# A change to a kernel

A Trainium2 kernel in raw Bass. Each change is traced through the code before it is run; then its result is given, and at the end why.

## The inputs

From the reference program:

~~~python
D_MODEL = 1024
BATCH = 1
SEQ = 2048
DEPTH = 1
DEC_BATCH = 1
DEC_SEQ = 64
PAST_LEN = 1024
CHUNK = 64
D_MIX = D_MODEL
D_CONV = D_MIX // 2
CONV_GROUPS = 8
CONV_W = 3
D_GLA = D_MIX - D_CONV
N_HEADS = 4
HEAD_V = D_GLA // N_HEADS
HEAD_K = HEAD_V // 2
D_QK = N_HEADS * HEAD_K
GATE_RANK = 16
GATE_TAU = 16.0
D_FF = 2816
FFN_CONV_W = 3
EPS = 1e-6
D_IN_PROJ = 3 * D_CONV + 2 * D_QK + D_GLA + GATE_RANK + D_GLA
SPLITS = list(np.cumsum([D_CONV, D_CONV, D_CONV, D_QK, D_QK, D_GLA, GATE_RANK])[:].tolist())
kernel_name = "hybrid_conv_gla_streaming_encoder_step"
_drawn_inputs = setup_inputs
def setup_inputs(seed: int = 0) -> dict:
    key = jax.random.key(seed)
    ks = jax.random.split(key, 20)
    f32 = jnp.float32
    nrm = lambda k, s, sc: jax.random.normal(k, s, f32) * sc
    return {
        "x_prompt": nrm(ks[0], (BATCH, SEQ, D_MODEL), 1.0),
        "x_sample": nrm(ks[1], (DEC_BATCH, DEC_SEQ, D_MODEL), 1.0),
        "state_conv": nrm(ks[2], (DEPTH, DEC_BATCH, CONV_W - 1, D_CONV), 1.0),
        "state_gla": nrm(ks[3], (DEPTH, DEC_BATCH, N_HEADS, HEAD_K, HEAD_V), 1.0),
        "state_ffn_conv": nrm(ks[4], (DEPTH, DEC_BATCH, FFN_CONV_W - 1, 2 * D_FF), 1.0),
        "w_in": nrm(ks[5], (DEPTH, D_MODEL, D_IN_PROJ), D_MODEL ** -0.5),
        "w_alpha": nrm(ks[6], (DEPTH, GATE_RANK, D_QK), GATE_RANK ** -0.5),
        "b_alpha": nrm(ks[7], (DEPTH, D_QK), 0.01),
        "conv_w": nrm(ks[8], (DEPTH, CONV_W, D_CONV), CONV_W ** -0.5),
        "g_conv": 1.0 + nrm(ks[9], (DEPTH, D_CONV), 0.02),
        "g_gla": 1.0 + nrm(ks[10], (DEPTH, HEAD_V), 0.02),
        "w_out": nrm(ks[11], (DEPTH, D_MIX, D_MODEL), D_MIX ** -0.5),
        "norm1": 1.0 + nrm(ks[12], (DEPTH, D_MODEL), 0.02),
        "norm2": 1.0 + nrm(ks[13], (DEPTH, D_MODEL), 0.02),
        "w_up": nrm(ks[14], (DEPTH, D_MODEL, 2 * D_FF), D_MODEL ** -0.5),
        "ffn_conv_w": nrm(ks[15], (DEPTH, FFN_CONV_W, 2 * D_FF), FFN_CONV_W ** -0.5),
        "w_down": nrm(ks[16], (DEPTH, D_FF, D_MODEL), D_FF ** -0.5),
        "final_norm": 1.0 + nrm(ks[17], (D_MODEL,), 0.02),
    }
def setup_inputs(seed=0):
    import zlib
    import numpy as np
    out = dict(_drawn_inputs(seed))
    spreads = {}
    factors = {'b_alpha': 8.0, 'g_conv': 4.526, 'g_gla': 6.947, 'norm2': 2.73, 'final_norm': 2.863}
    for name, (base, spread) in spreads.items():
        noise = np.random.default_rng([zlib.crc32(name.encode()), seed]).standard_normal(out[name].shape)
        drawn = base * np.exp(spread * noise) if base else spread * noise
        out[name] = __import__('jax').numpy.asarray(drawn.astype(out[name].dtype))
    for name, factor in factors.items():
        out[name] = (out[name] * factor).astype(out[name].dtype)
    return out
~~~

## The kernel

This version passes the check below. Parts that the changes do not touch are left out, as marked.

~~~python
from contextlib import ExitStack
import concourse.bass as bass
from concourse import mybir
F32 = mybir.dt.float32
F32R = mybir.dt.float32r
U32 = mybir.dt.uint32
ACT = mybir.ActivationFunctionType
ALU = mybir.AluOpType
P = 128
D = 1024
KT = D // P
SEQ = 2048
DEC = 64
D_CONV = 512
CJ = D_CONV // P
HEADS = 4
HK = 64
HV = 128
RANK = 16
TAU = 16.0
D_FF = 2816
NF = D_FF // P
# ... lines 23 to 27 left out
C_V = C_K + HEADS * HK
C_GR = C_V + HEADS * HV
C_R = C_GR + RANK
NB = 3
# ... lines 32 to 34 left out
TILES = [6, 6, 5]
NCOL = [768, 768, 580]
HALF = [384, 384, 290]
CHUNKS = [[(0, h), (h, h)] for h in HALF]
Z_CHUNKS = [[(0, 256), (256, 512)], [(0, 256), (256, 512)], [(0, 256), (256, 324)]]
WMAX = 768
CMAX = 384
# ... lines 42 to 44 left out
PIECES = [{2: [(0, 128)], 4: [(128, 128)], 6: [(256, 128)]},
# ... lines 46 to 55 left out
NP = 7
# ... lines 57 to 62 stand in the diff
LAST_HEAD_SHARE = [0, 0, 0, 2, 2, 2, 2]
# ... lines 64 to 70 left out
    return next(c for c, (c0, n) in enumerate(CHUNKS[b]) if col < c0 + n)
# ... lines 72 to 74 left out
    c0, n = chunk
# ... lines 76 to 78 left out
def is_last(f):
    return isinstance(f, int) and f == NF - 1
# ... lines 81 to 95 left out
def wait(eng, sem, value):
    if isinstance(value, int) and value <= 0:
        return
    eng.wait_ge(sem, value)
def build(nc, x_prompt, x_sample, state_conv, state_gla, state_ffn, w_in, w_alpha, b_alpha, conv_w,
          g_conv, g_gla, w_out, norm1, norm2, w_up, ffn_conv_w, w_down, final_norm,
          y_prompt, y_sample, conv_prompt, gla_prompt, ffn_prompt, conv_sample, gla_sample, ffn_sample):
    with ExitStack() as ctx:
        def sem(name):
            return ctx.enter_context(nc.semaphore(name))
        def place(name, at, shape, dt=F32):
            size = 4
            for n in shape[1:]:
                size *= n
            return nc.alloc_sbuf_tensor_at(name, shape, dt, offset=at), -(-(at + size) // 32) * 32
        at = -(-nc.sbuf_base // 32) * 32
        gain, at = place("gain", at, [P, D])
        ident, at = place("ident", at, [P, P])
        params, at = place("params", at, [P, 12, 2 * NF])
        ffn_half, at = place("ffn_half", at, [P, 2, 2, 2 * NF])
        ffn_tail, at = place("ffn_tail", at, [P, 2, 2 * NF])
        ffn_tail_s, at = place("ffn_tail_s", at, [P, 2, 2 * NF])
        conv_tail, at = place("conv_tail", at, [P, 2, CJ])
        conv_tail_s, at = place("conv_tail_s", at, [P, 2, CJ])
        eps_t, at = place("eps_t", at, [P, 1])
        ssq, at = place("ssq", at, [P, 8])
        msq, at = place("msq", at, [P, 8])
        rstd, at = place("rstd", at, [P, 8])
        decay, at = place("decay", at, [P, 2, 2])
# ... lines 125 to 134 stand in the diff
        raw, at = place("raw", at, [P, SLOTS, D])
        gla_y_at = at
        gla_y, at = place("gla_y", gla_y_at, [P, HEADS, WMAX])
        conv_y, at = place("conv_y", at, [P, CJ, WMAX])
        raw_gr, _ = place("raw_gr", at - 4 * KT * RANK, [P, KT, RANK])
        rows, _ = place("rows", gla_y_at, [2 * NF, 12, P])
        xs_b, _ = place("xs_b", gla_y_at + 16 * WMAX, [P, 4, WMAX])
        xs_last, _ = place("xs_last", gla_y_at, [P, 4, WMAX])
        xo, x_end = place("xo", x_at, [P, NP, 2, 4 * CMAX], F32R)
        xo_raw, _ = place("xo_raw", x_at, [P, NP, 2, 4 * CMAX])
# ... lines 145 to 147 left out
        resid, then = place("resid", at, [P, max(TILES), D])
# ... lines 149 to 151 left out
        at = then
        a_at = at
        conv_u, at = place("conv_u", a_at, [P, 2 + WMAX])
        rs_conv, _ = place("rs_conv", a_at, [P, WMAX])
        squares, at = place("squares", a_at, [P, D])
        t_at = at
        gate_in, at = place("gate_in", t_at, [2 * RANK, WMAX])
        lg, at = place("lg", at, [P, 2 * P])
        soft, at = place("soft", at, [P, 2 * P])
        b_cum, at = place("b_cum", at, [P, 2, P])
        q_exp, at = place("q_exp", at, [P, 2, 2, P])
        k_exp, at = place("k_exp", at, [P, 2, P])
        k_end, at = place("k_end", at, [P, 2, P])
        k_end_t, at = place("k_end_t", at, [P, HEADS, 2, HK])
        att, at = place("att", at, [P, HEADS, P])
        o_sq, t_end = place("o_sq", at, [P, HEADS, P])
        x_in, at = place("x_in", t_at, [P, NX, D])
        conv_sq, _ = place("conv_sq", at, [P, CJ, CMAX])
        x_n, at = place("x_n", at, [P, 2, D])
        at = max(at, t_end)
        tst, at = place("tst", at, [P, 4, 4, CMAX])
        tri, at = place("tri", at, [P, P])
        ones, at = place("ones", at, [P, P])
        gla_s, at = place("gla_s", at, [P, 2, HV])
        gla_s_smp, at = place("gla_s_smp", at, [P, 2, HV])
        w_al, at = place("w_al", at, [2 * RANK, 2 * P])
        w_gr, at = place("w_gr", at, [P, KT, 2 * RANK], F32R)
        b_al, a_end = place("b_al", at, [P, 2 * P])
        up_u, at = place("up_u", a_at, [P, 2, 2 + WMAX])
        up_y, at = place("up_y", at, [P, 2, WMAX])
        y_n, at = place("y_n", at, [P, 2, D])
        wd_raw, at = place("wd_raw", at, [P, D])
        wd_hi, at = place("wd_hi", at, [P, 2, D], F32R)
        wd_lo, at = place("wd_lo", at, [P, 2, D], F32R)
        hid_hi, at = place("hid_hi", at, [P, 2, WMAX], F32R)
        hid_lo, at = place("hid_lo", at, [P, 2, WMAX], F32R)
        tails_out, _ = place("tails_out", a_at, [2 * NF, 8, P])
        assert at <= a_end
        wu_raw, at = place("wu_raw", a_end, [P, 4, 512])
        wu_sum, at = place("wu_sum", at, [P, 4, 512])
        gain_2, _ = place("gain_2", at - 4 * D, [P, D])
        xs_a, _ = place("xs_a", a_end, [P, 4, WMAX])
        squares_2, _ = place("squares_2", x_at, [P, D])
# ... lines 195 to 201 stand in the diff
        lo_ready = [sem(f"lo_ready{s}") for s in range(SLOTS)]
        rows_zero, rows_ready, consts_ready, small_ready = sem("rows_zero"), sem("rows_ready"), sem("consts_ready"), sem("small_ready")
        rows_turned, params_ready = sem("rows_turned"), sem("params_ready")
        gain_ready, gain_2_ready = sem("gain_ready"), sem("gain_2_ready")
        gr_loaded, gr_high, gr_ready = sem("gr_loaded"), sem("gr_high"), sem("gr_ready")
        stored = [sem("stored0"), sem("stored1")]
        states_stored = sem("states_stored")
        tails_turned, tails_ready = sem("tails_turned"), sem("tails_ready")
        mid_stored, ops_stored, sums_stored = sem("mid_stored"), sem("ops_stored"), sem("sums_stored")
        gap_zero, x_sums = sem("gap_zero"), sem("x_sums")
# ... lines 212 to 214 left out
            def wait(self, eng, name, value):
                if self.base[name] + value > 0:
                    eng.wait_ge(self.sems[name], self.base[name] + value)
# ... lines 218 to 223 left out
                        "turned": 2 * tiles, "hi": 2 * tiles, "lo": 2 * tiles}
# ... lines 225 to 260 left out
        mix_sems = {name: sem(f"mix_{name}") for name in mix_counts(0)}
        first = [Norm(b, 0) for b in range(NB)]
        second = [Norm(b, 1) for b in range(NB)]
        final = [Norm(b, 2) for b in range(NB)]
        mixes = [Counts(mix_sems, {name: sum(mix_counts(blk)[name] for blk in range(b)) for name in mix_sems})
                 for b in range(NB)]
        up_done = sem("up_done")
        r1_read, c11_read = sem("r1_read"), sem("c11_read")
# ... lines 269 to 276 stand in the diff
        xo_high, xo_low_v, xo_low_p = sem("xo_high"), sem("xo_low_v"), sem("xo_low_p")
        resid_ready = [sem("resid_ready0"), sem("resid_ready1")]
        DOWN_BEFORE = [sum(2 * TILES[blk] * NF for blk in range(b)) for b in range(NB)]
# ... lines 280 to 301 left out
        def units(b):
            def v_unit(slot):
                src = w_in[0, 2 * slot * P:2 * (slot + 1) * P, C_V:C_V + HEADS * HV].rearrange("(k p) c -> p k c", p=P)
# ... lines 305 to 326 left out
        def load_unit(sp, unit):
            src, s, n = unit
# ... lines 329 to 333 left out
        def high_unit(act, unit, used=None):
            _, s, n = unit
# ... lines 336 to 339 left out
        def low_unit(pool, unit):
            _, s, n = unit
# ... lines 342 to 346 left out
        def mix_events(b):
            groups = [(j, m, c) for j in range(CJ) for m in range(3) for c in range(len(CHUNKS[b]))]
            steps = [(s, t) for t in range(TILES[b]) for s in ("XYZ" if tile_cols(b, t)[1] == P else "XZ")]
# ... lines 350 to 359 left out
        def low_part(eng, n, c0, w):
            return eng.tensor_tensor(xt_lo[:, HEADS + n, c0:c0 + w], gla_y[:, n, c0:c0 + w],
                                     xt_hi[:, HEADS + n, c0:c0 + w].bitcast(F32), ALU.subtract)
        def down_before(b, f):
            return DOWN_BEFORE[b] + f * (2 * TILES[b])
        def before(b, f, n):
# ... lines 366 to 371 stand in the diff
            return sum((TILES[blk] + 1 - t % 2) // 2 for blk in range(b)) + t // 2
        def tap_cols(b):
            return BTS[b] if b < NB - 1 else BTS[b] + GAP + DEC
        def wu_source(i):
            tile, n = (wu_raw, A_RAW[i]) if i in A_RAW else (wu_sum, A_SUM[i])
            return tile[:, n, :]
        def up_load(b, f):
            return [w_up_v[:, :, bass.ds(m * D_FF + f * P, P)] for m in range(2)]
# ... lines 380 to 385 left out
        def _(sp):
            def load_gain(src):
                sp.dma_start(gain[:, :], src.partition_broadcast(P)).then_inc(gain_ready, 16)
            def load_parameters():
                sp.wait_ge(rows_zero, 1)
                with nc.allow_non_contiguous_dma(reason="small parameters"):
# ... lines 392 to 397 left out
                    sp.dma_start(rows[0:CJ, G_CONV, :], g_conv[0].rearrange("(f p) -> f p", p=P)).then_inc(rows_ready, 16)
# ... lines 399 to 413 stand in the diff
            def store_result(b, t):
                final[b].wait(sp, "scaled", t + 1)
                m = tile_cols(b, t)[1]
                sp.dma_start(y_rows(b, t), y_n[0:m, t % 2, :]).then_inc(stored[t % 2], 16)
            for b in range(NB):
                mix, n1, n2 = mixes[b], first[b], second[b]
                prep = units(b)
                nt, c = TILES[b], HALF[b]
                def load_x(i, blk):
                    t = FIRST_ORDER[blk][i]
                    m = tile_cols(blk, t)[1]
                    sp.dma_start(x_in[0:m, i % NX, :], x_rows(blk, t)).then_inc(first_sems[f"loaded{i % NX}"], 16)
# ... lines 426 to 428 left out
                for t in range(0 if b else nt):
                    n1.wait(sp, "scaled", t - NX + 1)
# ... lines 431 to 495 left out
                for j, t in enumerate(LAST_ORDER[b]):
                    if b + 1 < NB and NX + j < TILES[b + 1]:
                        first[b + 1].wait(sp, "scaled", j + 1)
# ... lines 499 to 502 left out
                if b == NB - 1:
                    mix.wait(sp, "out_done", 8 * nt)
                    n2.wait(sp, "squared", nt)
                    for i in range(3, 5):
                        load_x_op(0, i)
# ... lines 508 to 553 stand in the diff
                    store_result(b - 1, t)
                    if t < TILES[b]:
                        load_resid(b, t)
            for b in range(NB):
                last = b == NB - 1
# ... lines 559 to 566 stand in the diff
                    sp.wait_ge(tails_ready, 2)
# ... lines 568 to 575 left out
            for par in range(2):
                sp.wait_ge(stored[par], 16 * sum((nt + 1 - par) // 2 for nt in TILES))
        @block.gpsimd
        def _(pool):
# ... lines 580 to 593 left out
            for b in range(NB):
                mix, n1, n2 = mixes[b], first[b], second[b]
# ... lines 596 to 631 left out
                for n in range(CJ):
                    mix.wait(pool, "y_hi", len(head_parts(b)) + n + 1)
                    mix.inc(pool.tensor_tensor(xt_lo[:, n, 0:ncol], conv_y[:, n, 0:ncol],
                                               xt_hi[:, n, 0:ncol].bitcast(F32), ALU.subtract), "y_lo")
# ... lines 636 to 638 left out
                if b == NB - 1:
                    mix.wait(pool, "y_lo", HEADS - 2 + CJ)
                    mix.wait(pool, "y_lo_first", 2 * nch)
# ... lines 642 to 652 stand in the diff
                pool.wait_ge(xo_high, NP * b + i + 1)
                v = [t[:, XO_AT[i], n, :].rearrange("p (k c) -> p k c", k=4)[:, :, 0:c] for t, n in ((xo, 1), (xo_raw, 1), (xo, 0))]
                for k in range(4):
                    last = pool.tensor_tensor(v[0][:, k], v[1][:, k], v[2][:, k].bitcast(F32), ALU.subtract)
                last.then_inc(xo_low_p, 1)
            def low_hidden(b, f, par):
# ... lines 659 to 667 left out
            def low_down(g, par):
                pool.wait_ge(wd_high, g + 1)
                for r in (slice(0, 512), slice(512, 1024)):
                    last = pool.tensor_tensor(wd_lo[:, par, r], wd_raw[:, r], wd_hi[:, par, r].bitcast(F32), ALU.subtract)
                last.then_inc(wd_low, 1)
# ... lines 673 to 699 stand in the diff
            for b in range(NB):
                last = b == NB - 1
                ffn_step(b, 0, 0)
                ffn_step(b, 1, 1)
                ffn_loop(pool, lambda f, d: ffn_step(b, f, d))
                ffn_step(b, NF - 2, 0)
# ... lines 706 to 708 left out
        def _(act):
# ... lines 710 to 716 left out
            def norm_copy(norm, i, b, t, halves):
                c0, m = tile_cols(b, t)
                for h in range(2):
                    norm.wait(act, "turned", 2 * i + h + 1)
# ... lines 721 to 723 left out
            def first_rstd(b, i):
                m = tile_cols(b, FIRST_ORDER[b][i])[1]
                first[b].wait(act, "scaled", i - 1 if b == 0 else 0)
                first[b].wait(act, f"loaded{i % NX}", 16 * (i // NX + 1))
                norm_rstd(first[b], i, m, x_in[0:m, i % NX, :], squares[0:m, :])
            def first_high(b, i):
# ... lines 730 to 742 stand in the diff
                v = [t[:, XO_AT[i], n, :].rearrange("p (k c) -> p k c", k=4)[:, :, 0:c] for t, n in ((xo, 0), (xo_raw, 1))]
                act.activation(v[0], v[1], ACT.Copy).then_inc(xo_high, 1)
# ... lines 745 to 751 left out
            def earlier_rows(b, m, f):
# ... lines 753 to 755 left out
                if b == NB - 1:
                    n = 2 + BTS[b]
                    act.activation(up_u[:, m, n:n + GAP], at_column(params[:, FFN_PREV:FFN_PREV + 2], col), ACT.Copy).then_inc(gap_rows, 1)
# ... lines 759 to 773 left out
            def high_hidden(b, f, par):
                g = b * NF + f
                act.wait_ge(gated, g + 1)
                prev = before(b, f, 1)
                if prev:
                    wait(act, down_done, down_before(*prev))
                n = BTS[b]
# ... lines 781 to 786 stand in the diff
                final[b].wait(act, "scaled", t - 1)
# ... lines 788 to 790 left out
            for b in range(NB):
                mix, n1, n2 = mixes[b], first[b], second[b]
# ... lines 793 to 796 left out
                def read_group(g):
# ... lines 798 to 800 left out
                    src = ps[:, g % 4, 0:w]
# ... lines 802 to 900 left out
                for ev in mix_events(b):
                    if ev[0] == "G":
                        _, j, m, c = ev
# ... lines 904 to 916 left out
                    more = t + 1 < nt
# ... lines 918 to 962 left out
                for j in range(nt + 2):
                    if j < nt:
                        m = tile_cols(b, order[j])[1]
                        n2.wait(act, "scaled", j - 1)
# ... lines 967 to 970 left out
                    if j == nt and nxt:
                        for i in (3, 4):
                            for u in units(nxt)["norm1", i]:
                                high_unit(act, u, (mix, "out_done", 8 * nt))
                    if j >= 2:
                        norm_copy(n2, j - 2, b, order[j - 2], (stash(b, 0), stash(b, 1)))
                    if nxt and NX <= j + 2 < TILES[nxt]:
# ... lines 978 to 1013 stand in the diff
                    high_x(b, 4)
                if edge == 1 and b:
                    act.preload_act_table_set("natural_log_exp_and_others")
# ... lines 1017 to 1027 stand in the diff
                earlier_rows(b, 0, f)
# ... lines 1029 to 1044 stand in the diff
                    for t in range(4, TILES[b - 1]):
                        final_rstd(b - 1, t)
                    act.preload_act_table(ACT.Silu)
                if edge == NF - 1 and b + 1 < NB:
# ... lines 1049 to 1052 left out
                act.wait_ge(c21_read, g + 1)
                wait(act, gated, g)
# ... lines 1055 to 1061 stand in the diff
                if edge == 0 and b:
                    act.preload_act_table_set("natural_log_exp_and_others")
# ... lines 1064 to 1080 left out
        def _(pe):
# ... lines 1082 to 1108 left out
            for b in range(NB):
                mix, n1, n2 = mixes[b], first[b], second[b]
# ... lines 1111 to 1227 left out
                for ev in mix_events(b):
                    if ev[0] == "G":
                        _, j, m, c = ev
# ... lines 1231 to 1240 left out
                    more = t + 1 < nt
# ... lines 1242 to 1284 left out
            def up_product(b, par, i):
# ... lines 1286 to 1292 stand in the diff
                nt = TILES[b]
                for n in share:
                    t, h = n // 2, n % 2
                    c0, m = tile_cols(b, t)
                    bank = 4 + (par * 2 * nt + n) % 4
                    pe.wait_ge(bank_free, down_before(b, f) + n + 1)
# ... lines 1299 to 1305 left out
                    last.then_inc(down_done, 1)
            def down_ready(b, f):
                g = b * NF + f
                pe.wait_ge(h_lo, g + 1)
                pe.wait_ge(wd_low, g + 1)
            def ffn_step(b, f, par):
                g = b * NF + f
                edge = f if isinstance(f, int) else None
                prev, prev2 = before(b, f, 1), before(b, f, 2)
                tails = tail_shares(*prev2) if prev2 else None
# ... lines 1316 to 1322 stand in the diff
                        else:
                            pe.wait_ge(xo_low_p, len(LOW_BY_P) * b + LOW_BY_P.index(i) + 1)
                    if i == 0:
                        wait(pe, c11_read, g - 1)
                    if i == 1:
                        wait(pe, c21_read, g)
                    if i == 2:
                        pe.wait_ge(r1_read, g + 1)
                    if i == 3:
                        pe.wait_ge(r2_read, g + 1)
                    if i == 4:
                        wait(pe, c12_read, g)
                    if i == 5:
                        pe.wait_ge(r3_read, g + 1)
                    if i == 6:
                        pe.wait_ge(c22_read, g + 1)
                    up_product(b, par, i).then_inc(up_done, 1)
                    if edge == 0 and b == 0 and i < 2:
                        turn_2(NB - 1, TILES[NB - 1] - 2 + i)
                    if prev2:
                        down(*prev2, par, tails[i])
                    if prev and heads[i]:
                        if not ready:
                            down_ready(*prev)
                        ready = True
                        down(*prev, 1 - par, heads[i])
# ... lines 1349 to 1364 left out
            for i in range(8):
                src = (ffn_tail, ffn_tail_s, conv_tail, conv_tail_s)[i // 2]
# ... lines 1367 to 1372 left out
        def _(dve):
# ... lines 1374 to 1381 left out
            def first_low(b, i):
                c0, m = tile_cols(b, FIRST_ORDER[b][i])
                norm = first[b]
                for h in range(2):
                    norm.wait(dve, "hi", 2 * i + h + 1)
# ... lines 1387 to 1390 left out
            def low_x(b, i):
                c = HALF[b]
                dve.wait_ge(xo_high, NP * b + i + 1)
                v = [t[:, XO_AT[i], n, :].rearrange("p (k c) -> p k c", k=4)[:, :, 0:c] for t, n in ((xo, 1), (xo_raw, 1), (xo, 0))]
                dve.tensor_tensor(v[0], v[1], v[2].bitcast(F32), ALU.subtract).then_inc(xo_low_v, 1)
            def sum_up(g, part):
# ... lines 1397 to 1405 stand in the diff
                else:
                    dve.tensor_tensor(s3, a0, g0, ALU.subtract).then_inc(wu_summed, 1)
                    dve.wait_ge(wu_summed, 4 * g + 2)
                    dve.tensor_tensor(s4, a1, s2, ALU.subtract).then_inc(wu_summed, 1)
            for b in range(NB):
                mix, n1, n2 = mixes[b], first[b], second[b]
# ... lines 1412 to 1482 left out
                for ev in mix_events(b):
                    if ev[0] == "G":
                        _, j, m, c = ev
# ... lines 1486 to 1489 left out
                        src = ps[:, gi % 3, 0:w]
# ... lines 1491 to 1520 left out
                    more = t + 1 < nt
# ... lines 1522 to 1541 left out
                def add_out(p, t):
                    m = tile_cols(b, t)[1]
                    for h in range(2):
                        s = slice(h * 512, (h + 1) * 512)
                        mix.wait(dve, "out_done", n_out + h + 1)
                        prev = x_in[0:m, 1 + t % 2, s] if p == 0 else resid[0:m, t, s]
                        mix.inc(dve.tensor_tensor(resid[0:m, t, s], ps[0:m, (n_out + h) % 4, :], prev, ALU.add), "out_read")
                    return n_out + 2
                for p in range(3):
                    for t in range(nt):
# ... lines 1552 to 1562 left out
                                                      ALU.add), "csum")
# ... lines 1564 to 1570 stand in the diff
                    t1, t2, t3, n4 = (tst[:, n, :, c0:c0 + w] for n in range(4))
                    dve.tensor_tensor(t1, c, a, ALU.subtract).then_inc(x_sums, 1)
                    dve.tensor_tensor(t3, d, c, ALU.subtract).then_inc(x_sums, 1)
                    dve.wait_ge(x_sums, done + 1)
                    dve.tensor_tensor(t2, d, t1, ALU.subtract).then_inc(x_sums, 1)
                    dve.wait_ge(x_sums, done + 3)
                    dve.tensor_tensor(n4, bb, t2, ALU.subtract).then_inc(x_sums, 1)
                    return done + 4
                order = LAST_ORDER[b]
                dve.wait_ge(gain_2_ready, 16)
                wait(dve, sums_stored, 16 * 4 * b)
# ... lines 1582 to 1588 left out
                for j in range(nt + 3):
# ... lines 1590 to 1595 left out
                    if b == NB - 1 and j == 1:
                        sum_up(0, 0)
                    if b == NB - 1 and j == 4:
                        low_x(0, 1)
                    if 1 <= j <= nt:
# ... lines 1601 to 1615 stand in the diff
                    t, h = n // 2, n % 2
                    m = tile_cols(b, t)[1]
                    s = slice(h * 512, (h + 1) * 512)
                    dve.wait_ge(down_done, down_before(b, f) + (n + 1))
                    bank = 4 + (par * 2 * nt + n) % 4
# ... lines 1621 to 1646 left out
            def put(b, m, bank, part, done):
                h = HALF[b]
                if b < NB - 1:
                    last = dve.tensor_tensor(up_u[:, m, 2 + h:2 + 2 * h], ps[:, bank, 0:h], part[:, 0:h], ALU.add)
                else:
                    n, s = BTS[b] - h, BTS[b] - h + GAP
                    dve.tensor_tensor(up_u[:, m, 2 + h:2 + h + n], ps[:, bank, 0:n], part[:, 0:n], ALU.add)
# ... lines 1654 to 1661 stand in the diff
                edge = f if isinstance(f, int) else None
                prev, prev2 = before(b, f, 1), before(b, f, 2)
                tails = tail_shares(*prev2) if prev2 else None
                heads = head_shares(*prev) if prev else None
                at_last = edge == NF - 1 and b + 1 < NB
                def adds(i):
                    if prev2:
                        add_down(*prev2, par, tails[i])
                    if prev:
                        add_down(*prev, 1 - par, heads[i])
                if prev:
                    finish_up(*prev)
                if edge == 0 and b:
                    low_x(b, 3)
                adds(0)
# ... lines 1677 to 1682 stand in the diff
                adds(1)
                if b == 0 and not is_last(f):
                    sum_up(g + 1, 0)
                    sum_up(g + 1, 1)
                adds(2)
                dve.wait_ge(up_done, NP * g + 4)
                dve.tensor_tensor(r_3[:, 0:h], ps[:, 1, 0:h], r_1[:, 0:h], ALU.add).then_inc(r3_read, 1)
# ... lines 1690 to 1692 left out
                dve.wait_ge(up_done, NP * g + 5)
# ... lines 1694 to 1758 left out
~~~

## The check

Each version is built for the chip and then run in the instruction-level simulator with its race detector on. The run must end, and the outputs must be finite and agree with the reference within bounds. A version can fail by a data race, a semaphore race, a deadlock, NaN or inf, wrong values, a read of memory that it has not written, or a refusal by the build. The simulator fills memory that was never written with NaN and refuses most reads of bytes that still belong to an earlier tile.

## Change 1, to the kernel above

~~~diff
--- before.py
+++ after.py
@@ -57,6 +57,8 @@
 S1, S2, S3, S4 = 0, 1, 2, 3
 A_RAW = {0: 0, 2: 1, 5: 3}
 A_SUM = {1: S2, 3: S3, 4: S1, 6: S4}
+WQ_AT = [0, 1, 4, 5, 2, 3, 6]
+SPLIT = [tuple(range(NP)), tuple(A_RAW), tuple(A_RAW)]
 X_SUM = {4: 0, 1: 1, 3: 2, 5: 3}
 HEAD_SHARE = {12: [0, 0, 0, 0, 1, 2, 2], 10: [0, 0, 0, 0, 1, 1, 2]}
 TAIL_SHARE = {12: [2, 2, 2, 1, 0, 0, 0], 10: [2, 2, 1, 1, 0, 0, 0]}
@@ -125,10 +127,10 @@
         w_at = at
         w_hi, w_mid = place("w_hi", w_at, [P, SLOTS, D], F32R)
         w_lo, at = place("w_lo", w_mid, [P, SLOTS, D], F32R)
-        wq_hi, r1_at = place("wq_hi", w_at, [P, NP, 512], F32R)
-        wq_lo, r2_at = place("wq_lo", w_mid, [P, NP, 512], F32R)
-        r_1, _ = place("r_1", r1_at, [P, CMAX])
-        r_2, _ = place("r_2", r2_at, [P, CMAX])
+        wq, r_at = place("wq", w_at, [P, NP, 2, 512], F32R)
+        r_1, r_at = place("r_1", r_at, [P, CMAX])
+        r_2, r_at = place("r_2", r_at, [P, CMAX])
+        assert r_at <= at
         x_at = at
         xt_hi, at = place("xt_hi", x_at, [P, KT, WMAX], F32R)
         xt_lo, at = place("xt_lo", at, [P, KT, WMAX], F32R)
@@ -195,7 +197,7 @@
         assert at <= nc.sbuf_usable_end
         ps = ctx.enter_context(nc.psum_tensor("ps", [P, 8, 512], F32))
         x_mid = nc.dram_tensor("x_mid", [SEQ + DEC, D], F32).ap()
-        w_sums = nc.dram_tensor("w_sums", [NF, P, 4, 512], F32).ap()
+        w_ops = nc.dram_tensor("w_ops", [NF, 1 + len(A_SUM), P, 2, 512], F32).ap()
         x_ops = nc.dram_tensor("x_ops", [NB, NP, P, 4, CMAX], F32).ap()
         raw_ready = [sem(f"raw_ready{s}") for s in range(SLOTS)]
         hi_ready = [sem(f"hi_ready{s}") for s in range(SLOTS)]
@@ -269,8 +271,10 @@
         r2_read, r3_read, c22_read, c21_read, c12_read = (sem(f"{n}_read") for n in ("r2", "r3", "c22", "c21", "c12"))
         halo, gap_rows, y_g, y_a, taps_g, taps_a = sem("halo"), sem("gap_rows"), sem("y_g"), sem("y_a"), sem("taps_g"), sem("taps_a")
         silu, gated, h_hi, h_lo = sem("silu"), sem("gated"), sem("h_hi"), sem("h_lo")
-        wu_loaded, wu_summed, wu_hi, wu_lo = sem("wu_loaded"), sem("wu_summed"), sem("wu_hi"), sem("wu_lo")
-        wu_stored, wu_cached = sem("wu_stored"), sem("wu_cached")
+        wu_summed, wu_hi, wu_lo = sem("wu_summed"), sem("wu_hi"), sem("wu_lo")
+        wu_loaded = [sem("wu_loaded0"), sem("wu_loaded1")]
+        op_stored = [sem(f"op_stored{n}") for n in range(len(A_SUM))]
+        op_loaded = [sem(f"op_loaded{n}") for n in range(len(A_SUM))]
         wd_loaded, wd_high, wd_low = sem("wd_loaded"), sem("wd_high"), sem("wd_low")
         down_done, bank_free, down_half = sem("down_done"), sem("bank_free"), sem("down_half")
         xo_loaded = [sem(f"xo_loaded{i}") for i in range(NP)]
@@ -366,6 +370,11 @@
             if not isinstance(f, int) or f >= n:
                 return b, f - n
             return (b - 1, NF + f - n) if b else None
+        def after(b, f):
+            return (b + 1, 0) if is_last(f) else (b, f + 1)
+        def splits(b, f, i):
+            steps = NP * f if b == 0 else NP * NF + len(A_RAW) * ((b - 1) * NF + f)
+            return steps + sum(n <= i for n in SPLIT[b])
         def sums_before(b):
             return sum(4 * sum(len(v) for v in PIECES[blk].values()) for blk in range(b))
         def stores_before(b, t):
@@ -399,15 +408,26 @@
                     sp.dma_start(rows[0:1, G_GLA, :], g_gla).then_inc(rows_ready, 16)
             def load_up(b, f):
                 for m, src in enumerate(up_load(b, f)):
-                    sp.dma_start(wu_raw[:, 2 * m:2 * m + 2, :].rearrange("p n (k c) -> p (n k) c", c=P), src).then_inc(wu_loaded, 16)
-            def store_sums(f):
-                sp.dma_start(w_sums[bass.ds(f, 1)].rearrange("o p n c -> p (o n) c"), wu_sum[:, :, :]).then_inc(wu_stored, 16)
-            def load_sums(f):
-                sp.dma_start(wu_sum[:, :, :], w_sums[bass.ds(f, 1)].rearrange("o p n c -> p (o n) c")).then_inc(wu_cached, 16)
+                    sp.dma_start(wu_raw[:, 2 * m:2 * m + 2, :].rearrange("p n (k c) -> p (n k) c", c=P), src).then_inc(wu_loaded[m], 16)
+            def load_up_first(b, f):
+                sp.dma_start(wu_raw[:, 0:2, :].rearrange("p n (k c) -> p (n k) c", c=P), up_load(b, f)[0]).then_inc(wu_loaded[0], 16)
+            def load_up_last(b, f):
+                sp.dma_start(wu_raw[:, 3, :].rearrange("p (k c) -> p k c", c=P), up_load(b, f)[1][:, 4:8]).then_inc(wu_loaded[1], 16)
+            def kept(f, i):
+                return w_ops[bass.ds(f, 1), 1 + A_SUM[i]].rearrange("o p s c -> p (o s) c")
+            def store_op(f, i):
+                sp.wait_ge(wu_lo, splits(0, f, i))
+                sp.dma_start(kept(f, i), wq[:, WQ_AT[i]].bitcast(F32)).then_inc(op_stored[A_SUM[i]], 16)
+            def load_op(b, f, i):
+                sp.wait_ge(up_done, NP * (b * NF + f - 1) + i + 1)
+                sp.wait_ge(op_stored[A_SUM[i]], 16 * NF)
+                sp.dma_start(wq[:, WQ_AT[i]].bitcast(F32), kept(f, i)).then_inc(op_loaded[A_SUM[i]], 16)
             def load_x_op(b, i):
                 c = HALF[b]
                 sp.dma_start(xo_raw[:, XO_AT[i], 1, :].rearrange("p (k c) -> p k c", k=4)[:, :, 0:c],
                              x_ops[b, i, :, :, 0:c]).then_inc(xo_loaded[i], 16)
+            def load_down(f):
+                sp.dma_start(wd_raw[:, :], w_down[0, bass.ds(f * P, P), :]).then_inc(wd_loaded, 16)
             def load_resid(b, t):
                 m = tile_cols(b, t)[1]
                 sp.dma_start(resid[0:m, t, :], mid_rows(b, t)).then_inc(resid_ready[t // 4], 16)
@@ -508,46 +528,58 @@
                 n2.wait(sp, "hi", 2 * nt)
                 for i, half, c0 in ((0, 0, 0), (2, 1, 0), (6, 1, c)):
                     sp.dma_start(x_ops[b, i, :, :, 0:c], stash(b, half)[:, :, c0:c0 + c]).then_inc(ops_stored, 16)
+                if b == NB - 1:
+                    sp.wait_ge(wu_lo, splits(0, 0, 5))
+                    load_up(0, 1)
                 sp.wait_ge(x_sums, sums_before(b + 1))
+                if b == NB - 1:
+                    sp.wait_ge(ops_stored, 16 * 3 * NB)
+                    for i in range(5, NP):
+                        load_x_op(0, i)
                 for i, n in X_SUM.items():
                     sp.dma_start(x_ops[b, i, :, :, 0:c], tst[:, n, :, 0:c]).then_inc(sums_stored, 16)
-            sp.wait_ge(ops_stored, 16 * 3 * NB)
-            for i in range(5, NP):
-                load_x_op(0, i)
-            sp.wait_ge(sums_stored, 16 * 4 * NB)
+                if b == NB - 1:
+                    second[b].wait(sp, "turned", 2 * nt)
+                    sp.wait_ge(sums_stored, 16 * 4 * NB)
+                    load_down(0)
             sp.wait_ge(states_stored, 16 * 2)
-            second[NB - 1].wait(sp, "turned", 2 * TILES[NB - 1])
             sp.wait_ge(mid_stored, 16 * sum(TILES))
-            sp.wait_ge(wu_summed, 4)
-            store_sums(0)
-            sp.wait_ge(wu_lo, 6)
-            load_up(0, 1)
-            def ffn_step(b, f, more=True):
+            def ffn_step(b, f, more=True, load=True):
                 g = b * NF + f
-                if isinstance(f, int) and f == 0 and b == 0:
+                edge = f if isinstance(f, int) else None
+                if b == 0 and edge == 0:
+                    for i in (1, 3, 4):
+                        store_op(f, i)
                     for t in range(TILES[0]):
                         load_resid(0, t)
-                wait(sp, wd_low, g)
-                sp.dma_start(wd_raw[:, :], w_down[0, bass.ds(f * P, P), :]).then_inc(wd_loaded, 16)
-                last_f = is_last(f)
-                if last_f and b + 1 < NB:
-                    for i in range(NP):
+                else:
+                    wait(sp, wd_low, g)
+                    load_down(f)
+                if b == 0:
+                    store_op(f, 6)
+                nb, nf = after(b, f)
+                then = after(nb, nf)
+                for i in range(NP):
+                    if edge == NF - 1 and b + 1 < NB:
                         sp.wait_ge(up_done, NP * g + i + 1)
                         load_x_op(b + 1, i)
-                if b < NB - 1 or not last_f:
-                    if b or last_f:
-                        sp.wait_ge(wu_lo, NP * (g + 1))
-                        sp.wait_ge(wu_stored, 16 * NF)
-                        load_sums(0 if last_f else f + 1)
-                    else:
-                        sp.wait_ge(wu_summed, 4 * (g + 2))
-                        store_sums(f + 1)
-                if isinstance(f, int) and f == 1 and b:
-                    results(b, range(2, TILES[b - 1]))
-                if more:
-                    sp.wait_ge(wu_lo, NP * (g + 1) + 6)
-                    load_up(b, f + 2 if not isinstance(f, int) or f + 2 < NF else f + 2 - NF)
-                if isinstance(f, int) and f == 0 and b:
+                    if more and i in A_SUM:
+                        if nb:
+                            load_op(nb, nf, i)
+                        elif i < 6:
+                            store_op(nf, i)
+                    if load and nb and i == 2:
+                        sp.wait_ge(wu_lo, splits(nb, nf, 2))
+                        load_up_first(*then)
+                    if load and nb and i == 5:
+                        sp.wait_ge(wu_lo, splits(nb, nf, 5))
+                        load_up_last(*then)
+                    if edge == 1 and b and i in (1, 3):
+                        results(b, range(i + 1, min(i + 3, TILES[b - 1])))
+                if load and not nb:
+                    sp.wait_ge(wu_lo, splits(nb, nf, 5))
+                    load_up(*then)
+                if edge == 0 and b:
                     results(b, range(2))
             def results(b, tiles):
                 for t in tiles:
@@ -559,8 +591,8 @@
                 ffn_step(b, 0)
                 ffn_step(b, 1)
                 ffn_loop(sp, lambda f, d: ffn_step(b, f))
-                ffn_step(b, NF - 2, more=not last)
-                ffn_step(b, NF - 1, more=not last)
+                ffn_step(b, NF - 2, load=not last)
+                ffn_step(b, NF - 1, more=not last, load=not last)
             b = NB - 1
             for t in range(TILES[b]):
                 if t == TILES[b] - 1:
@@ -642,11 +674,13 @@
                     for t in (xs_last, xs_b):
                         pool.memset(t[:, :, BTS[b]:BTS[b] + GAP], 0.0).then_inc(gap_zero, 1)
                         pool.memset(t[:, :, BTS[b] + GAP + DEC:ncol], 0.0).then_inc(gap_zero, 1)
-            def low_up(g, i):
-                pool.wait_ge(wu_hi, NP * g + i + 1)
+            def low_up(b, f, i):
+                if i not in SPLIT[b]:
+                    return
+                pool.wait_ge(wu_hi, splits(b, f, i))
                 src = wu_source(i)
                 for r in (slice(0, 256), slice(256, 512)):
-                    last = pool.tensor_tensor(wq_lo[:, i, r], src[:, r], wq_hi[:, i, r].bitcast(F32), ALU.subtract)
+                    last = pool.tensor_tensor(wq[:, WQ_AT[i], 1, r], src[:, r], wq[:, WQ_AT[i], 0, r].bitcast(F32), ALU.subtract)
                 last.then_inc(wu_lo, 1)
             def low_x(b, i):
                 c = HALF[b]
@@ -673,27 +707,24 @@
             mixes[NB - 1].wait(pool, "cy", CJ)
             pool.memset(up_u[:, :, 0:GAP], 0.0).then_inc(halo, 1)
             mixes[NB - 1].wait(pool, "out_done", 6 * TILES[NB - 1])
-            low_up(0, 0)
-            low_up(0, 1)
+            low_up(0, 0, 0)
+            low_up(0, 0, 1)
             low_x(0, 2)
-            low_up(0, 2)
-            low_up(0, 3)
-            mixes[NB - 1].wait(pool, "out_done", 8 * TILES[NB - 1])
-            low_up(0, 4)
-            low_up(0, 5)
+            for i in range(2, NP - 1):
+                low_up(0, 0, i)
             def ffn_step(b, f, par, more=True):
                 g = b * NF + f
                 first_f = isinstance(f, int) and f == 0
                 prev = before(b, f, 1)
-                low_up(g, NP - 1)
+                low_up(b, f, NP - 1)
                 if prev:
                     low_hidden(*prev, 1 - par)
                 if first_f:
                     low_x(b, 4)
                 for i in range(NP - 1):
                     if more:
-                        low_up(g + 1, i)
-                    if i == 4:
+                        low_up(*after(b, f), i)
+                    if i == (5 if first_f and b == 0 else 4):
                         low_down(g, par)
                 if is_last(f) and b + 1 < NB:
                     low_x(b + 1, 2)
@@ -730,13 +761,23 @@
                 norm_copy(first[b], i, b, FIRST_ORDER[b][i], (xt_hi[:, 0:4], xt_hi[:, 4:8]))
             def at_column(t, col):
                 return t[:, :, bass.ds(col, 1)].rearrange("p a b -> p (a b)")
-            def sums_ready(g, n, cached):
-                if cached:
-                    act.wait_ge(wu_cached, 16 * (g - NF + 1))
+            def high_up(b, f, i):
+                if i not in SPLIT[b]:
+                    return
+                g = b * NF + f
+                if i in A_RAW:
+                    act.wait_ge(wu_loaded[A_RAW[i] // 2], 16 * (g + 1))
+                    if b == 0 and i == 5:
+                        act.wait_ge(wu_summed, 4 * g + 4)
                 else:
-                    act.wait_ge(wu_summed, 4 * g + n + 1)
-            def high_up(g, i):
-                act.activation(wq_hi[:, i, :], wu_source(i), ACT.Copy).then_inc(wu_hi, 1)
+                    act.wait_ge(wu_summed, 4 * g + A_SUM[i] + 1)
+                    wait(act, op_stored[A_SUM[i]], 16 * g)
+                act.activation(wq[:, WQ_AT[i], 0], wu_source(i), ACT.Copy).then_inc(wu_hi, 1)
+            def keep_first_product(b, g, par):
+                h = HALF[b]
+                act.wait_ge(up_done, NP * g + 1)
+                wait(act, c21_read, g)
+                act.activation(r_1[:, 0:h], ps[:, 3 * par, 0:h], ACT.Copy).then_inc(r1_read, 1)
             def high_x(b, i):
                 c = HALF[b]
                 act.wait_ge(xo_loaded[i], 16 * (b + 1))
@@ -781,6 +822,12 @@
                 if b == NB - 1:
                     act.activation(hid_s[:, par, 0:DEC], up_y[:, 0, n + GAP:n + GAP + DEC], ACT.Copy)
                 act.activation(hid_hi[:, par, 0:n], up_y[:, 0, 0:n], ACT.Copy).then_inc(h_hi, 1)
+            def high_down(b, f, par):
+                act.wait_ge(wd_loaded, 16 * (b * NF + f + 1))
+                prev = before(b, f, 1)
+                if prev:
+                    wait(act, down_done, down_before(*prev))
+                act.activation(wd_hi[:, par, :], wd_raw[:, :], ACT.Copy).then_inc(wd_high, 1)
             def final_rstd(b, t):
                 m = tile_cols(b, t)[1]
                 act.wait_ge(bank_free, 4 + down_before(b, NF - 1) + 2 * (t + 1))
@@ -978,36 +1025,33 @@
                         first_rstd(nxt, j + 2)
                     if b == NB - 1:
                         if j == 1:
-                            act.wait_ge(wu_loaded, 32)
-                            high_up(0, 0)
+                            high_up(0, 0, 0)
+                            high_up(0, 0, 1)
                         if j == 2:
                             high_x(0, 1)
                         if j == 3:
-                            act.wait_ge(wu_summed, S2 + 1)
-                            high_up(0, 1)
-                        if j == 4:
                             high_x(0, 2)
-                        if j == 5:
-                            high_up(0, 2)
+                        if j == nt:
+                            mix.wait(act, "out_done", 8 * nt)
+                            high_up(0, 0, 2)
+                            keep_first_product(0, 0, 0)
             act.preload_act_table(ACT.Silu)
-            act.wait_ge(wu_summed, S3 + 1)
-            high_up(0, 3)
+            high_up(0, 0, 3)
             high_x(0, 3)
-            mixes[NB - 1].wait(act, "out_done", 8 * TILES[NB - 1])
-            high_up(0, 4)
-            high_up(0, 5)
+            high_up(0, 0, 4)
+            high_up(0, 0, 5)
             def ffn_step(b, f, par, more=True):
                 g = b * NF + f
                 h = HALF[b]
                 edge = f if isinstance(f, int) else None
+                first_of_all = b == 0 and edge == 0
                 prev = before(b, f, 1)
+                nb, nf = after(b, f)
                 if prev:
                     finish_up(*prev)
-                act.wait_ge(up_done, NP * g + 1)
-                wait(act, c21_read, g)
-                act.activation(r_1[:, 0:h], ps[:, 3 * par, 0:h], ACT.Copy).then_inc(r1_read, 1)
-                sums_ready(g, S4, b > 0)
-                high_up(g, 6)
+                if not first_of_all:
+                    keep_first_product(b, g, par)
+                high_up(b, f, 6)
                 if prev:
                     high_hidden(*prev, 1 - par)
                 if edge == 0:
@@ -1017,11 +1061,10 @@
                     final_rstd(b - 1, 2)
                     final_rstd(b - 1, 3)
                 if more:
-                    act.wait_ge(wu_loaded, 32 * (g + 2))
-                    high_up(g + 1, 0)
+                    act.wait_ge(up_done, NP * g + 1)
+                    high_up(nb, nf, 0)
                     act.wait_ge(up_done, NP * g + 2)
-                    sums_ready(g + 1, S2, b > 0 or is_last(f))
-                    high_up(g + 1, 1)
+                    high_up(nb, nf, 1)
                 act.wait_ge(up_done, NP * g + 3)
                 wait(act, taps_a, 2 * g)
                 act.activation(up_u[:, 0, 2:2 + h], ps[:, 3 * par, 0:h], ACT.Copy).then_inc(c11_read, 1)
@@ -1029,16 +1072,13 @@
                 if edge == 0:
                     high_x(b, 5)
                 if more:
-                    high_up(g + 1, 2)
+                    high_up(nb, nf, 2)
                     act.wait_ge(up_done, NP * g + 4)
-                    sums_ready(g + 1, S3, b > 0 or is_last(f))
-                    high_up(g + 1, 3)
+                    high_up(nb, nf, 3)
                     act.wait_ge(up_done, NP * g + 5)
-                    high_up(g + 1, 4)
-                act.wait_ge(wd_loaded, 16 * (g + 1))
-                if prev:
-                    wait(act, down_done, down_before(*prev))
-                act.activation(wd_hi[:, par, :], wd_raw[:, :], ACT.Copy).then_inc(wd_high, 1)
+                    high_up(nb, nf, 4)
+                if not first_of_all:
+                    high_down(b, f, par)
                 if edge == 0:
                     high_x(b, 6)
                 if edge == 1 and b:
@@ -1055,7 +1095,9 @@
                 taps_start(b, 1, f).then_inc(y_g, 1)
                 if more:
                     act.wait_ge(up_done, NP * g + 6)
-                    high_up(g + 1, 5)
+                    high_up(nb, nf, 5)
+                if first_of_all:
+                    high_down(b, f, par)
                 if edge == NF - 1 and b + 1 < NB:
                     high_x(b + 1, 2)
                     high_x(b + 1, 3)
@@ -1286,7 +1328,7 @@
                 c = HALF[b]
                 bank = {0: 3 * par, 2: 3 * par, 4: 2, 6: 2}.get(i, 1)
                 return product(ps[:, bank, 0:c], [
-                    (wq_hi[:, i, k * P:(k + 1) * P], wq_lo[:, i, k * P:(k + 1) * P],
+                    (wq[:, WQ_AT[i], 0, k * P:(k + 1) * P], wq[:, WQ_AT[i], 1, k * P:(k + 1) * P],
                      xo[:, XO_AT[i], 0, k * CMAX:k * CMAX + c], xo[:, XO_AT[i], 1, k * CMAX:k * CMAX + c]) for k in range(4)],
                     first=i in (0, 1, 4), skip=True)
             def down(b, f, par, share):
@@ -1316,7 +1358,10 @@
                 heads = head_shares(*prev) if prev else None
                 ready = False
                 for i in range(NP):
-                    pe.wait_ge(wu_lo, NP * g + i + 1)
+                    if i in SPLIT[b]:
+                        pe.wait_ge(wu_lo, splits(b, f, i))
+                    else:
+                        pe.wait_ge(op_loaded[A_SUM[i]], 16 * (g - NF + 1))
                     if edge == 0:
                         if i in LOW_BY_V:
                             pe.wait_ge(xo_low_v, len(LOW_BY_V) * b + LOW_BY_V.index(i) + 1)
@@ -1397,9 +1442,9 @@
                 a0, a1, g0, g1 = (wu_raw[:, n, :] for n in range(4))
                 s1, s2, s3, s4 = (wu_sum[:, n, :] for n in range(4))
                 if part == 0:
-                    dve.wait_ge(wu_loaded, 32 * (g + 1))
+                    for loaded in wu_loaded:
+                        dve.wait_ge(loaded, 16 * (g + 1))
                     wait(dve, wu_lo, NP * g)
-                    wait(dve, wu_stored, 16 * g)
                     dve.tensor_tensor(s1, g0, g1, ALU.add).then_inc(wu_summed, 1)
                     dve.wait_ge(wu_summed, 4 * g + 1)
                     dve.tensor_tensor(s2, s1, a0, ALU.subtract).then_inc(wu_summed, 1)
@@ -1564,7 +1609,7 @@
                         if p == 0 and t == nt - 1:
                             conv_norm()
                 done = sums_before(b)
-                def combine(c0, w):
+                def combine(b, c0, w, done):
                     h = HALF[b]
                     a, bb = (stash(b, half)[:, :, c0:c0 + w] for half in range(2))
                     c, d = (stash(b, half)[:, :, h + c0:h + c0 + w] for half in range(2))
@@ -1601,15 +1646,16 @@
                         m = tile_cols(b, order[j - 1])[1]
                         n2.buffer_free(dve, "turned", j - 1)
                         norm_scale(n2, j - 1, m, resid[0:m, order[j - 1], :], gain_2, x_n)
-                    if b == NB - 1:
-                        for c0, w in PIECES[b].get(j - 2, []):
-                            n2.wait(dve, "hi", 2 * (j - 2))
-                            done = combine(c0, w)
+                    if b == NB - 1 and j == nt:
+                        n2.wait(dve, "scaled", nt)
+                        sum_up(0, 1)
+                        n2.wait(dve, "hi", 2 * 3)
+                        done = combine(b, *PIECES[b][3][0], done)
                 if nxt:
                     for n, piece in PIECES[b].items():
                         n2.wait(dve, "hi", 2 * n)
                         for c0, w in piece:
-                            done = combine(c0, w)
+                            done = combine(b, c0, w, done)
             def add_down(b, f, par, share):
                 nt = TILES[b]
                 for n in share:
@@ -1654,8 +1700,10 @@
                     last = dve.tensor_tensor(up_u[:, m, 2 + h + s:2 + h + s + DEC], ps[:, bank, s:s + DEC], part[:, s:s + DEC], ALU.add)
                 last.then_inc(done, 1)
             dve.memset(msq[:, 0:1], 0.0).then_inc(bank_free, 4)
-            sum_up(0, 1)
             low_x(0, 3)
+            def last_combine():
+                second[NB - 1].wait(dve, "hi", 2 * TILES[NB - 1])
+                combine(NB - 1, *PIECES[NB - 1][5][0], sums_before(NB - 1) + 4)
             def ffn_step(b, f, par, more=True):
                 g = b * NF + f
                 h = HALF[b]
@@ -1677,6 +1725,8 @@
                 dve.wait_ge(up_done, NP * g + 2)
                 dve.wait_ge(r1_read, g + 1)
                 dve.tensor_tensor(r_2[:, 0:h], ps[:, 1, 0:h], r_1[:, 0:h], ALU.add).then_inc(r2_read, 1)
+                if edge == 0 and b == 0:
+                    last_combine()
                 if edge == 1 and b:
                     final_scale(b - 1, 2)
                     final_scale(b - 1, 3)
~~~

### Trace

1. The hunks, in order.
- Constants: `WQ_AT`; `SPLIT` is all 7 operands for b=0, (0,2,5) for b=1,2.
- `wq` [P,7,2,512] replaces `wq_hi`/`wq_lo` at `w_at`; `r_1`, `r_2` follow it.
- DRAM `w_ops` replaces `w_sums`.
- Semaphores `wu_loaded[2]`, `op_stored[4]`, `op_loaded[4]`.
- `after`, `splits`.
- SP: partial up-loads, `store_op`, `load_op`, `load_down`; last mix block and `ffn_step` reordered.
- Pool: `low_up(b,f,i)`; the `out_done` 8·nt wait is removed.
- ACT: `high_up` with its own waits, `keep_first_product`, `high_down`; prologue reordered.
- PE: reads `wq`; waits `wu_lo` or `op_loaded`.
- DVE: `sum_up(0,1)` moves earlier; the last block's `combine` is split, and `last_combine` moves into `ffn_step(0,0)`.

2. Layout. A unit holds D=1024 floats, 4 KiB per slot. The old layout puts 7·2 KiB plus 1536 B into `w_hi`, so SLOTS ≥ 4; the bank-style `% 4` is unrelated and SLOTS itself is left out. With SLOTS=4, `w_hi`+`w_lo` is 32768 B; `wq` is 28672 B and `r_1`, `r_2` end at 31744, so the assert holds. `wq[n]` for n=0..3 is `w_hi` slot n, n=4..6 is `w_lo` slot n-4, and `r_1`, `r_2` lie in `w_lo` slot 3. Operands 0,1 go to `w_hi` 0,1; operands 2,3 to `w_lo` 0,1; operands 4,5 to `w_hi` 2,3; operand 6 to `w_lo` 2.

3. Do prologue writes hit weights the output projection still reads? The old code held operands 0..3 (slots 0,1) behind `out_done` 6·nt and operands 4,5 (slots 2,3) behind 8·nt, so the last pass reads slots 2,3. New operands 0..3 lie in slots 0,1 of hi and lo. ACT issues `mix.wait(act, "out_done", 8 * nt)` at j==nt, before `high_up(0,0,2)`, `keep_first_product` (`r_1` in `w_lo` 3) and operands 4,5,6. Pool's `low_up(0,0,4)` waits `wu_hi >= 5`, raised after that ACT wait, so the removed Pool wait is covered. `r_2` is written after `r1_read >= 1`, likewise covered. `high_up(0,0,1)` now writes slot 1 at j=1; j=0 squares a `resid` tile, whose waits are left out.

4. Counts. `splits(0,f,i) = 7f+i+1`, equal to the old values. `splits(1,0,0) = 154+1`, i=2 gives 156, i=5 gives 157; `splits(1,1,0)=158`; `splits(2,0,0) = 154+66+1`. ACT raises `wu_hi` seven times per step for b=0 (operand 6 of f at step f), three afterwards; `high_up(0,21,6)` gives 154 before `high_up(1,0,0)`. `op_loaded` waits 16·(g-21): g=22 gives 16, from `load_op(1,0,i)` at step (0,21). `wu_loaded[m]` gets one DMA per step each. The numbers agree.

5. Is `wu_raw` reloaded safely? For b=0, `load_up` waits `splits(nb,nf,5)`, and `high_up` i=5 now waits `wu_summed >= 4g+4`, so DVE's reads of a0,g0,a1 are finished. At step (0,20): nb=0, nf=21, `then` = (1,0), a full load. At (0,21): nb=1, `load_up_first(1,1)` after `wu_lo >= 156` rewrites slots 0,1, whose readers are operands 0,2; `load_up_last` after 157 rewrites slot 3. `sum_up` for g=21 finished long before. At (2,19) `then` = (2,21); (2,20) has load False. Closed by those waits.

6. `wq` against the cache DMAs. `high_up` for a sum operand waits `op_stored >= 16g`, the store of the previous f. Operands 1,3,4 of f+1 are stored in step f, operand 6 of f in step f. `load_op` waits `up_done` past PE's read of the previous operand and `op_stored >= 352`, which covers both the DRAM write and the store's read of `wq`. Each `op_loaded` has one DMA in flight, since the next waits on `up_done`. The `wu_sum` overwrite waits `wu_lo >= 7g` for part 0; part 1 follows it.

7. Cycle in a steady b=0 step? SP at step f: `wd_low >= g`, `store_op(f,6)` (wu_lo 7f+7), `store_op(f+1,1)`, 3, 4, then `load_up(f+2)`. ACT `high_up(f+1,1)` needs the store of (f,1), issued in step f-1. `high_up(f,6)` needs the store of (f-1,6), also earlier. `high_down` needs `load_down(f)`, first in SP's step. No loop forms.

8. Cycle in the prologue? SP in the last block waits `hi` 2·nt, issues the `ops_stored` stores, then `wu_lo >= 6`, `load_up(0,1)`, then `x_sums >= sums_before(3)`.
`wu_lo >= 6` needs Pool's `low_up(0,0,5)`, needing ACT `high_up(0,0,5)`, after `high_x(0,3)` (loaded earlier by `range(3, 5)`) and `wu_summed >= 4` from `sum_up(0,1)` at j==nt. This resolves.
The full `x_sums` needs `last_combine`, in DVE's `ffn_step(0,0)` after `up_done >= 2` and `r1_read >= 1`. PE products 0 and 1 need `wu_lo` 1,2 and x operands 0,1, handled in or before the j loop. After product 0 PE runs `turn_2(NB-1, 3)` and after product 1 `turn_2(NB-1, 4)`; `last_combine` waits `hi` 10, from ACT's `norm_copy` at j=6, needing turn of tile 4. ACT at j=5: `norm_copy(3)` needs product 0 then the turn; `high_up(0,0,2)`, `keep_first_product` needs `up_done >= 1`. Product 1 needs `wu_lo >= 2`, from `high_up(0,0,1)` at j=1, needing `wu_summed >= S2+1 = 2`, from `sum_up(0,0)` at DVE j=1. Does DVE j=1 depend on ACT past j=1? `sum_up(0,0)` comes before `norm_scale` in that trip and waits only on the loads and on its own first sum. It resolves.
Before `last_combine`, DVE runs `low_x(0,3)`, waiting `xo_high >= 4`; ACT gives it after `high_up(0,0,3)`, needing `wu_summed >= 3`, already issued. Fine.

9. The delayed loads. x operands 5,6 and `load_down(0)` follow the `x_sums` wait. ACT step (0,0): `high_up(0,0,6)`, `high_x(0,4)`, `high_up(0,1,0)` needs `wu_loaded[0] >= 32`, issued before the `x_sums` wait. `high_up(0,1,1)` needs `wu_summed >= 6`, DVE after `last_combine`, and `op_stored[S2] >= 16`, from `store_op(0,1)` in SP's `ffn_step(0,0)`, after `x_sums`, `sums_stored`, `mid_stored`. None of these needs ACT beyond the j loop. `sum_up(1,0)` waits `wu_lo >= 7`: Pool `low_up(0,0,6)` needs only `high_up(0,0,6)`. Pool's `low_down` at i==5 matches ACT's `high_down` after `high_up(0,1,5)`. No cycle.

10. Aliasing around the late `last_combine`. It writes `tst` and reads `stash`; `tst` overlays the FFN region from `a_at`. With NX left out, its exact offset cannot be formed; `load_down(0)` waits `sums_stored` in full, which suggests `wd_raw` is guarded, and `wd_hi`, `hid_*` follow it. `up_u` (6160 B from `a_at`) ends near `squares` plus `x_in`, below `tst`. `stash` is left out; the names `xs_last`/`xs_b` lie in `gla_y`/`conv_y`, and `load_x_op(0,5..6)` waits both `x_sums` and `ops_stored`. `sum_up(0,1)` writes s3,s4, the last 4096 B of `wu_sum`, which is `gain_2`; `n2.wait(dve, "scaled", nt)` would close that if all nt scalings precede it. It stands after the `1 <= j <= nt` block, so tile nt-1 is scaled in the same trip first. `PIECES[2]` keys 3 and 5 are left out; `+ 4` matches one combine of four increments.

11. `results` at edge 1: i=1 stores tiles 2,3, i=3 tiles 4,5. DVE `final_scale` 2,3 follows `up_done >= 7g+2`; the following `load_op` i=3 is for step f+1, so PE's step f is not held. The `.bitcast(F32)` DMAs from SP carry no cast.

12. Weighing. No certain fault was found in counts, cycles or overlays. The riskiest new accesses are `load_op` into `wq`, closed by its `up_done` and `op_stored >= 16 * NF` waits, and the write over `gain_2`, closed by the `scaled` wait. Residual risk lies in unseen overlays. The forecast is a pass.

Verdict before the run: it passes the check (chance of passing: 66 in 100).

### Result

The version passed the check.

## Why change 1 passed

A near version read memory that it had not written, or went out of bounds:

~~~text
RuntimeError: Attempt to read data for sbuf tensor wq_raw_65 (id: 22) accessed memory that's potentially conflicting with
  - wq_64 (line 112, 
~~~

From that version to this one:

~~~diff
--- before.py
+++ after.py
@@ -129,5 +129,4 @@
         w_lo, at = place("w_lo", w_mid, [P, SLOTS, D], F32R)
         wq, r_at = place("wq", w_at, [P, NP, 2, 512], F32R)
-        wq_raw, _ = place("wq_raw", w_at, [P, NP, 2, 512])
         r_1, r_at = place("r_1", r_at, [P, CMAX])
         r_2, r_at = place("r_2", r_at, [P, CMAX])
@@ -419,9 +418,9 @@
             def store_op(f, i):
                 sp.wait_ge(wu_lo, splits(0, f, i))
-                sp.dma_start(kept(f, i), wq_raw[:, WQ_AT[i]]).then_inc(op_stored[A_SUM[i]], 16)
+                sp.dma_start(kept(f, i), wq[:, WQ_AT[i]].bitcast(F32)).then_inc(op_stored[A_SUM[i]], 16)
             def load_op(b, f, i):
                 sp.wait_ge(up_done, NP * (b * NF + f - 1) + i + 1)
                 sp.wait_ge(op_stored[A_SUM[i]], 16 * NF)
-                sp.dma_start(wq_raw[:, WQ_AT[i]], kept(f, i)).then_inc(op_loaded[A_SUM[i]], 16)
+                sp.dma_start(wq[:, WQ_AT[i]].bitcast(F32), kept(f, i)).then_inc(op_loaded[A_SUM[i]], 16)
             def load_x_op(b, i):
                 c = HALF[b]
~~~

The most exposed new accesses are the two cache DMAs on the operand buffer. ACT fills it with `act.activation(wq[:, WQ_AT[i], 0], ...)` and Pool with `pool.tensor_tensor(wq[:, WQ_AT[i], 1, r], ...)`, both under the name `wq`. `store_op` reads `wq[:, WQ_AT[i]].bitcast(F32)`, the tensor that was written, after `wu_lo >= splits(0, f, i)`.

The near version placed a second tensor, `wq_raw`, at the same `w_at`, and both DMAs used it. Its first access is likely the read in `store_op`: `load_op`, its only writer among the printed lines, waits for `op_stored >= 16 * NF` = 352. The bytes therefore still belonged to `wq`, and the message names that pair, `wq_raw_65` against `wq_64`, though not the instruction.

The rule is the simulator's: most reads under one tensor's name of bytes that another holds are refused, as this one was. `xo_raw` also aliases `xo`, but `load_x_op` writes under `xo_raw` before `high_x` reads it.

The bitcast also makes both sides F32; the Trainium skill, "DMA: Bandwidth & Descriptors", says a float32r destination always casts and only GpSimd DMAs cast. The alias addresses the same bytes, so its refusal is likely the checker's alone; the chip is not run.

The trace in hindsight. Step 6, with its 352 and step 4's counts (155, 156, 157, 158, 221), decided the ordering. The trace named the right DMAs but checked only waits and casting (step 11), never the tensor name `store_op` reads under.

Step 9 is false in "None of these needs ACT beyond the j loop": `last_combine` follows `low_x(0, 3)`, which waits for ACT's `high_x(0, 3)` after that loop, and SP's `wu_lo >= 6` needs `high_up(0, 0, 5)`, also after it. Both precede `high_up(0, 1, 1)` in ACT's order, so there is still no cycle.

Step 3 is false in "operands 4,5 (slots 2,3)": at 2 KiB each, the old operands 4 and 5 lay in slot 2, and operand 6 and `r_1` in slot 3. Step 10 is false in "ends near `squares` plus `x_in`": `up_u` ends inside `squares`, before `x_in` starts, which is still below `tst`.

Resting on left-out lines or a guess: step 2 (`SLOTS`=4), step 3 (slots inferred from old waits; the j=1 write), step 8 (`turn_2`, x operand 0), step 10 (`tst`, `stash`, `PIECES`). The pass settles these for the simulator only.

To carry over. When a change adds a DMA that reads an SBUF buffer in another dtype, check that the bytes were written under the tensor name being read; a second tensor placed at the same offset and first read was refused by the simulator, while `.bitcast(F32)` of the written tensor passed.
